# A change to a kernel

A Trainium2 kernel in raw Bass. Each change is traced through the code before it is run; then its result is given, and at the end why.

## The inputs

From the reference program:

~~~python
D_MODEL = 1024
BATCH = 1
SEQ = 128
DEPTH = 2
DEC_BATCH = 1
DEC_SEQ = 512
PAST_LEN = 128
GRID_W = 64
ROPE_BASE = 10000.0
EPS = 1e-6
Q_BLOCK = 128
DA_HEADS = 4
DA_DH = 64
DA_OUT = DA_HEADS * 2 * DA_DH
MLA_HEADS = 8
MLA_Q_RANK = 256
MLA_KV_RANK = 128
MLA_NOPE = 64
MLA_ROPE = 32
MLA_V = 64
MLA_OUT = MLA_HEADS * MLA_V
SWA_HEADS = 8
SWA_KV_HEADS = 2
SWA_DH = 64
WINDOW = 128
W_BLOCK = 128
SWA_OUT = SWA_HEADS * SWA_DH
IN_SIZES = (DA_OUT, DA_OUT, DA_OUT, MLA_Q_RANK, MLA_KV_RANK, MLA_ROPE,
            SWA_HEADS * SWA_DH, SWA_KV_HEADS * SWA_DH, SWA_KV_HEADS * SWA_DH)
IN_COLS = 3 * DA_OUT + MLA_Q_RANK + MLA_KV_RANK + MLA_ROPE + SWA_HEADS * SWA_DH + 2 * SWA_KV_HEADS * SWA_DH
N_EXPERTS = 16
EXPERT_FF = 1024
CAPACITY_FACTOR = 2
kernel_name = 'hybrid_flow_prefix_diffmla_swa_ec'
~~~

The reference program's inputs, by name, type and shape:

~~~text
x_prompt: float32 [1, 128, 1024]
x_sample: float32 [1, 512, 1024]
cache_da_k: float32 [1, 2, 128, 4, 128]
cache_da_v: float32 [1, 2, 128, 4, 128]
cache_mla_ckv: float32 [1, 2, 128, 128]
cache_mla_krope: float32 [1, 2, 128, 32]
cache_swa_k: float32 [1, 2, 128, 2, 64]
cache_swa_v: float32 [1, 2, 128, 2, 64]
c: float32 [1, 1024]
c_ctx: float32 [1024]
w_ada: float32 [2, 1024, 6144]
b_ada: float32 [2, 6144]
norm1: float32 [2, 1024]
norm2: float32 [2, 1024]
w_in: float32 [2, 1024, 2720]
da_lq1: float32 [2, 64]
da_lk1: float32 [2, 64]
da_lq2: float32 [2, 64]
da_lk2: float32 [2, 64]
da_subln: float32 [2, 128]
mla_q_norm: float32 [2, 256]
mla_w_qb: float32 [2, 256, 768]
mla_kv_norm: float32 [2, 128]
mla_w_kvb: float32 [2, 128, 1024]
swa_sink: float32 [2, 8]
w_gate: float32 [2, 1024, 3072]
w_br_da: float32 [2, 512, 1024]
w_br_mla: float32 [2, 512, 1024]
w_br_swa: float32 [2, 512, 1024]
w_o: float32 [2, 1024, 1024]
w_router: float32 [2, 1024, 16]
w_ff1: float32 [2, 16, 1024, 1024]
w_ff3: float32 [2, 16, 1024, 1024]
w_ff2: float32 [2, 16, 1024, 1024]
final_norm: float32 [1024]
~~~

## The kernel

This version passes the check below. Parts that the changes do not touch are left out, as marked.

~~~python
import math
from contextlib import ExitStack
import numpy as np
import concourse.bass as bass
from concourse import mybir
FP32 = mybir.dt.float32
FP32R = mybir.dt.float32r
ALU = mybir.AluOpType
ACT = mybir.ActivationFunctionType
AX = mybir.AxisListType
P = 128
D = 1024
KT = D // P
DEPTH = 2
NLAT, NPR, NCTX = 512, 128, 128
T = NLAT + NPR
# ... lines 17 to 19 left out
KEYS = NLAT + NCTX + NPR
KEY_TILES = KEYS // P
# ... lines 22 to 24 left out
DA_H, DH = 4, 64
QR, KVR, MROPE, MNOPE, MV, MH = 256, 128, 32, 64, 64, 8
MQ = MNOPE + MROPE
SW_H, SW_KV = 8, 2
BR = 512
IN_COLS = 3 * BR + QR + KVR + MROPE + SW_H * DH + 2 * SW_KV * DH
MLA_AT = 3 * BR
SWQ_AT = MLA_AT + QR + KVR + MROPE
SWK_AT = SWQ_AT + SW_H * DH
SWV_AT = SWK_AT + SW_KV * DH
NE, FF = 16, 1024
CAP_L, CAP_P = 2 * NLAT // NE, 2 * NPR // NE
CAP = CAP_L + CAP_P
PAIRS = NE // 2
SLOTS_P = NE * CAP_P
NEG = -1.0e30
# ... lines 41 to 46 stand in the diff
        out[name] = (at, at + width)
        at += width
    return out, at
CONST, CONST_COLS = _layout([
    ("ident", P), ("swap", P), ("swap32", MROPE), ("ones", P), ("mask", 4 * P),
# ... lines 52 to 55 left out
def shape_constants():
# ... lines 57 to 66 left out
    put("swap32", slice(MNOPE, MQ), swap[:MROPE, :MROPE])
    put("ones", slice(0, P), 1.0)
    before = np.where(p[None, :] >= p[:, None], 0.0, NEG)
    after = np.where(p[None, :] <= p[:, None], 0.0, NEG)
# ... lines 71 to 81 left out
    a64 = angles(DH)
    a64 = np.concatenate([a64, a64])
    a32 = angles(MROPE)
    put("cos64", slice(0, P), np.cos(a64))
    put("sin64", slice(0, P), np.sin(a64))
    put("cos32", slice(MNOPE, MQ), np.cos(a32))
    put("sin32", slice(MNOPE, MQ), np.sin(a32))
# ... lines 89 to 95 left out
def chunk_plan():
    loads, frees, at = [], [], {}
    blocks = iter(range(len(ADA)))
    def block(l, kind, c0, width=512):
        loads.append((l, kind, 0, c0, width))
        loads.append((l, kind, HALF, c0, width))
        return [len(loads) - 2, len(loads) - 1]
    def dense(l, name, kind, c0, width=512):
        at[l, name] = len(loads)
        frees.extend(block(l, kind, c0, width))
# ... lines 106 to 117 left out
    for l in range(DEPTH):
# ... lines 119 to 121 left out
        for name, b in (("da_v", 2), ("da_q", 0), ("da_k", 1)):
            dense(l, name, "in", b * BR)
        gates(l, 0, "br_da")
        dense(l, "mla_in", "in", MLA_AT, QR + KVR + MROPE)
        dense(l, "sw_q", "in", SWQ_AT)
        for kind, width in (("qb", MH * MQ), ("kvb", MH * (MNOPE + MV))):
# ... lines 128 to 131 left out
        dense(l, "sw_kv", "in", SWK_AT, 2 * SW_KV * DH)
# ... lines 133 to 140 left out
    for n in range(len(loads)):
        s = n if n < RING else slots[frees[n - RING]]
# ... lines 143 to 148 left out
CHUNKS, AT, SLOT, USE = chunk_plan()
assert PAIR_CHUNKS % RING == 0
# ... lines 151 to 162 left out
MM, _mm_dense = _turns([
    ("norm1", 1), ("da_v", TT), ("da_q", 4), ("da_k_rot", 12), ("da_s", 2 * DA_N),
    ("da_out", 16), ("mla_in", 10), ("kr_rot", 1), ("mla_v", KEY_TILES),
# ... lines 166 to 182 left out
SW_Q = [MM["mla_in"] + n for n in (4, 6, 8, 9)]
MLA_NORM = [MM["mla_in"] + n for n in (5, 7)]
# ... lines 185 to 188 left out
H_TILES, H_AT = [], {}
def _h_tiles(name, turns, chunks, cols):
    H_AT[name] = len(H_TILES)
    for t_, c_, (c0, width) in zip(turns, chunks, cols):
        H_TILES.append((t_, c_, c0, width))
_four = [(m * P, P) for m in range(4)]
def _gate_chunks(g):
    return [("gate", g, m // 4) for m in range(KT)]
# ... lines 197 to 203 stand in the diff
_h_tiles("sw_gate", [MM["sw_out"] + 2 * m for m in range(KT)], _gate_chunks(2), _four * 2)
H_N = len(H_TILES)
def h_tile(l, q):
    turn, place, c0, width = H_TILES[q]
    return turn, AT[(l, *place)] if len(place) > 1 else AT[l, place[0]], c0, width
# ... lines 209 to 211 left out
UK = HALF // UNITS
# ... lines 213 to 251 left out
def build(nc, a):
    ctx = ExitStack()
    with ctx:
# ... lines 255 to 262 left out
        def rounded(name, host, at, shape):
            return nc.alloc_sbuf_tensor_at(name, shape, FP32R, offset=place[host] + 4 * at)
# ... lines 265 to 270 left out
        ring = [sb(f"ring{i}", [P, HALF, 512]) for i in range(RING)]
        x = sb("x", [P, KT, T])
        h = sb("h", [P, KT, T])
        merged = sb("merged", [P, KT, T])
        tok = merged[:, :, :].rearrange("p k t -> p (k t)").rearrange("p (t c) -> p t c", c=D)
# ... lines 276 to 284 stand in the diff
        const = sb("const", [P, CONST_COLS])
        rows = sb("rows", [NROWS, P])
        cols = sb("cols", [P, NROWS])
        mod = sb("mod", [P, 48, 2])
# ... lines 289 to 292 left out
        bc = sb("bc", [P, 4 * DH + SW_H + 2])
# ... lines 294 to 317 left out
        da_q, da_k = view(0, 4, T), view(2560, 4, KEYS)
# ... lines 319 to 324 left out
        cq, ckv = view(0, 2, T), view(1280, KEYS)
        ml_v = view(2048, KEY_TILES, 512)
        ml_q = [view(5120 + i * T, T) for i in range(2)]
        ml_k = [view(6400 + i * KEYS, KEYS) for i in range(2)]
        ml_o = view(7936, 4, T)
        ml_p = [view(at, T) for at in (10496, 11136, 14912)]
        sw_q, sw_kraw = view(12288, 4, T), view(2560, KEYS)
        sw_k = view(3328, 2, KEYS)
        sw_v = view(4864, KEY_TILES, SW_KV * DH)
        sw_vraw = view(6656, T)
# ... lines 335 to 337 left out
        w_lo = [rounded(f"w_lo{i}", "scratch", 2048 + i * UK * 512, [P, UK, 512]) for i in range(SPLITS)]
        w_hi = [rounded(f"w_hi{i}", "h", i * UK * 512, [P, UK, 512]) for i in range(SPLITS)]
        x_hi = [rounded("xa_hi", "scratch", 6144, [P, KT, CAP]), rounded("xb_hi", "scratch", 7424, [P, KT, P])]
        x_lo = [rounded("xa_lo", "scratch", 6784, [P, KT, CAP]), rounded("xb_lo", "scratch", 8448, [P, KT, P])]
        hid = view(9472, FF)
        hid_hi = [rounded("hida_hi", "h", 2 * CHUNK, [P, KT, P]), rounded("hidb_hi", "merged", 3 * D, [P, KT, P])]
        hid_lo = [rounded("hida_lo", "scratch", 10496, [P, KT, P]), rounded("hidb_lo", "merged", 4 * D, [P, KT, P])]
        ye_hi = rounded("ye_hi", "scratch", 11520, [P, D])
        ye_lo = rounded("ye_lo", "pt", 0, [P, D])
# ... lines 347 to 349 left out
        hot_t = rounded("hot_t", "scratch", 14592, [P, NLAT])
# ... lines 351 to 363 left out
        mm = [ctx.enter_context(nc.psum_tensor(f"mm{i}", [P, 1024], FP32)) for i in range(2)]
        tp = ctx.enter_context(nc.psum_tensor("tp", [P, 1024], FP32))
        oo = [ctx.enter_context(nc.psum_tensor(f"oo{i}", [P, 512], FP32)) for i in range(2)]
        slot_in = [sem(f"slot{i}_in") for i in range(RING)]
        chunks_free = sem("chunks_free")
        mm_full = [sem(f"mm{i}_full") for i in range(2)]
        mm_empty = [sem(f"mm{i}_empty") for i in range(2)]
# ... lines 371 to 397 left out
        h_hi_ready, h_lo_ready = sem("h_hi_ready"), sem("h_lo_ready")
# ... lines 399 to 423 left out
        def wait_mm_empty(eng, l, j, e=None):
            eng.wait_ge(mm_empty[j % 2], mm_count(l, j, e))
        def wait_mm_read(eng, l, j, e=None):
            eng.wait_ge(mm_empty[j % 2], mm_count(l, j, e) + 1)
# ... lines 428 to 448 left out
            before, after = [t - 1] * (t > 0), [t + 1] * (t < LT - 1)
            return before + [t, LT] + after, 0 if before else P
        def sw_slot(u, what, m=0, n=1):
            lo = 10 * (u % 4) + 2 * ("max", "neg", "sum", "sink", "weight").index(what) + m
# ... lines 453 to 458 stand in the diff
        def pair_part(l, e, m):
            return l * LAYER_UNITS + e * PAIR_UNITS + (m + 1)
        def pair_used(l, e, p):
# ... lines 462 to 464 left out
        def ada_plan(l, g):
            begin, copied, turned, kept = [[[] for _ in range(KT)] for _ in range(4)]
            for mb in range(2):
                for i, n in enumerate(gate_blocks(l, g, mb)):
                    for step, table in enumerate((begin, copied, turned, kept)):
# ... lines 470 to 473 left out
        def _(sp):
# ... lines 475 to 477 left out
            def chunk_source(l, kind, k0, c0, width):
# ... lines 479 to 485 left out
                return a[w][l, r0:r0 + HALF * P, c0:c0 + width].rearrange("(k p) c -> p k c", p=P)
            def chunk_target(kind, to, width):
                if kind == "qb":
                    return to[:, :, :].rearrange("p k c -> p (k c)")[:, 0:2 * MH * MQ].rearrange(
                        "p (k c) -> p k c", k=2)
                if kind == "kvb":
                    return to[:, :, :].rearrange("p k c -> p (k c)")[:, 0:MH * (MNOPE + MV)]
                return to[:, :, 0:width]
            for l in range(DEPTH):
# ... lines 495 to 503 left out
                for i, key in enumerate(("da_lq1", "da_lk1", "da_lq2", "da_lk2")):
                    sp.dma_start(bc[:, i * DH:(i + 1) * DH], a[key][l].partition_broadcast(P)).then_inc(small_in, 16)
                sp.dma_start(bc[:, 4 * DH:4 * DH + SW_H], a["swa_sink"][l].partition_broadcast(P)).then_inc(small_in, 16)
                sp.dma_start(bc[:, 4 * DH + SW_H:], a["lam"][l].partition_broadcast(P)).then_inc(small_in, 16)
# ... lines 508 to 511 left out
                def load(i):
                    of, kind, k0, c0, width = CHUNKS[i]
                    sp.wait_ge(chunks_free, i + 1)
                    sp.dma_start(chunk_target(kind, chunk(i), width),
                                 chunk_source(of, kind, k0, c0, width)).then_inc(slot_in[SLOT[i]], 16)
                first = AT["ada", 0] if l == 0 else AT[l, "da_v"]
                for i in range(first, first + RING):
# ... lines 519 to 522 left out
                sp.dma_start(ctx_in[:, KVR + MNOPE:KVR + MQ], a["cache_mla_krope"][0, l]).then_inc(ctx_kin, 16)
# ... lines 524 to 526 left out
                for i in range(first + RING, AT[l, "da_q"]):
# ... lines 528 to 530 left out
                for i in range(max(first + RING, AT[l, "da_q"]), AT[l, "sw_kv"]):
# ... lines 532 to 538 left out
                for n, tiles in enumerate((slice(0, 2), slice(2, KT))):
                    sp.dma_start(x[:, tiles, :], a["x_spill"][:, tiles, :]).then_inc(x_back[n], 16)
                load(AT[l, "pairs"] - 1)
                with sp.Fori(0, PAIRS) as e:
# ... lines 543 to 545 left out
                    for half, blocks in ((0, hidden), (1, hidden), (0, out), (1, out)):
                        for w, c0 in blocks:
                            for k0 in (0, HALF):
                                sp.wait_ge(chunks_free, e * PAIR_CHUNKS + (i + 1))
                                sp.dma_start(chunk(i)[:, :, :],
                                             a[w][l, 2 * e + half, k0 * P:(k0 + HALF) * P, c0:c0 + 512]
                                             .rearrange("(k p) c -> p k c", p=P)).then_inc(slot_in[SLOT[i]], 16)
# ... lines 553 to 560 left out
        def _(pool):
            pool.sem_inc(chunks_free, RING)
# ... lines 563 to 566 left out
            for l in range(DEPTH):
# ... lines 568 to 597 left out
                consumed(MM["mla_in"] + 3, 2)
# ... lines 599 to 610 left out
                for u in range(SW_PAIRS):
                    width = len(sw_tiles(u // SW_P)[0]) * P
                    pool.wait_ge(sw_weight, l * SW_PAIRS + u + 1)
                    for m in range(2):
                        last = pool.tensor_scalar(sw_p[u % 3][m][:, 0:width], sw_p[u % 3][m][:, 0:width],
                                                  sw_slot(u, "weight", m), 1.0, ALU.mult, ALU.mult)
# ... lines 617 to 640 left out
        def _(pe):
# ... lines 642 to 656 left out
            def norm_of_x(l, turn, n):
                pe.wait_ge(sum_ready, n)
                wait_mm_empty(pe, l, turn)
                for lo, hi in ((0, 512), (512, T)):
                    last = pe.matmul(mm[turn % 2][:, lo:hi], ones, tmp[2][:, lo:hi], start=True, stop=True)
                last.then_inc(mm_full[turn % 2], 1)
            def norm_sum(l, turn, sq0, used0, tiles):
                wait_mm_empty(pe, l, turn)
                for k in range(tiles):
                    pe.wait_ge(sq_ready, l * PER_LAYER["sq_ready"] + (sq0 + k + 1))
                    for lo, hi in ((0, 512), (512, T)):
                        last = pe.matmul(mm[turn % 2][:, lo:hi], ones, tmp[k % 2][:, lo:hi],
# ... lines 669 to 673 left out
            def weight(i, k, c0, c1):
                return chunk(i + k // HALF)[:, k % HALF, c0:c1]
            def ada_begin(n):
                if n >= 2:
                    pe.wait_ge(ada_done, n - 1)
                for half in range(2):
                    i = AT["ada", n] + half
                    wait_chunk(pe, i)
                    for kk in range(HALF):
                        last = pe.matmul(oo[n % 2][32 * kk:32 * (kk + 1), 0:512], c_t[:, half * HALF + kk, :],
                                         chunk(i)[:, kk, :], start=(half == 0), stop=(half == 1),
                                         tile_position=(0, 32 * kk))
                last.then_inc(ada_full, 1)
            def ada_turn(n):
                pe.wait_ge(ada_read, n + 1)
                for m in range(4):
                    last = pe.matmul(oo[n % 2][:, 2 * m:2 * m + 2], ada_sum[:, m * P:(m + 1) * P], c_("parts"),
                                     start=(m == 0), stop=(m == 3), skip_group_check=True)
# ... lines 692 to 698 stand in the diff
                    pe.wait_ge(dw_ready, l * 2 * H_N + (u + 1))
                    for kk in range(HALF):
# ... lines 701 to 711 stand in the diff
                for m in range(KT):
                    c = AT[l, "gate", g, m // 4]
                    if m % 4 == 0:
# ... lines 715 to 721 left out
                    product(mm[(j + 1) % 2], lambda k: weight(c + 2, k, m0, m0 + P), lambda k: o_t[:, k, :], 4)\
# ... lines 723 to 727 left out
            def values(l, c, turn, c0, width, before):
                for t in range(TT):
                    j = turn + t
                    wait_mm_empty(pe, l, j)
                    for k in range(KT):
                        if t == 0:
                            before(k)
                        last = pe.matmul(mm[j % 2][:, 0:width], h[:, k, t * P:(t + 1) * P],
                                         weight(c, k, c0, c0 + width), start=(k == 0), stop=(k == KT - 1))
# ... lines 737 to 743 left out
            def latent_keys(t):
                return [(0, 512, 0), (512, T, 512)] if t < LT else [(T, KEYS, 0)]
# ... lines 746 to 753 left out
            for l in range(DEPTH):
# ... lines 755 to 777 left out
                def da_rotate(m):
                    src = da_q[:, m, 0:NLAT] if m < 4 else da_k[:, m - 4, 0:NLAT]
                    j = DA_ROT[m]
                    wait_mm_read(pe, l, MM["da_q"] + m if m < 4 else DA_K[m - 4])
# ... lines 782 to 785 left out
                for m in range(4):
                    da_rotate(m)
                    product_h(l, H_AT["da_k"] + m)
# ... lines 789 to 791 left out
                for m in range(4):
                    last = pe.transpose(tp[:, m * P:(m + 1) * P], da_k[:, m, T:KEYS], ident)
# ... lines 794 to 799 left out
                def da_score(i):
# ... lines 801 to 805 left out
                    for lo, hi, at in pieces:
                        for m in range(2):
                            r = slice(m * DH, (m + 1) * DH)
# ... lines 809 to 844 left out
                pe.transpose(tp[0:MQ, P:2 * P], ctx_in[:, KVR:KVR + MQ], ident).then_inc(t_full, 1)
                wait_chunks(l, AT[l, "mla_in"], 2)
                for m in range(4):
                    product_h(l, H_AT["mla_in"] + m)
                wait_chunks(l, AT[l, "sw_q"], 2)
# ... lines 850 to 856 left out
                wait_mm_read(pe, l, MM["mla_in"] + 3)
# ... lines 858 to 872 left out
                def project_head(hd, piece):
# ... lines 874 to 877 left out
                    if piece == 0:
                        product(mm[j % 2][0:MQ, :], lambda k: wqb[:, k, hd * MQ:(hd + 1) * MQ],
                                lambda k: cq[:, k, :], 2).then_inc(mm_full[j % 2], 1)
# ... lines 881 to 885 left out
                    else:
                        pe.matmul(mm[j % 2][MNOPE:MQ, 0:NLAT], c_("swap32", slice(MNOPE, MQ)),
                                  ml_q[hd % 2][MNOPE:MQ, 0:NLAT], start=True, stop=True).then_inc(mm_full[j % 2], 1)
# ... lines 889 to 892 left out
                pe.transpose(tp[:, P:P + MROPE], ml_k[0][MNOPE:MQ, T:KEYS],
                             ident[MNOPE:MQ, MNOPE:MQ]).then_inc(t_full, 1)
# ... lines 895 to 960 left out
                pe.transpose(tp[:, 0:P], sw_kraw[:, T:KEYS], ident).then_inc(t_full, 1)
# ... lines 962 to 1112 left out
                def job(q, e, last_pair, before=None):
# ... lines 1114 to 1119 left out
                    for c in range(JOB_UNITS):
# ... lines 1121 to 1126 left out
                        for kk in range(UK):
                            k = (c % (2 * UNITS)) * UK + kk
                            for i, (a_, b_) in enumerate(((hi, w_lo), (lo, w_hi), (hi, w_hi))):
                                last = pe.matmul(out[0:rows_, bank:bank + 512], a_[:, k, 0:rows_],
                                                 b_[n % SPLITS][:, kk, :], start=(k == 0 and i == 0),
# ... lines 1132 to 1175 left out
        def _(act):
            def copy(out, in_, scale=1.0):
                return act.activation(out, in_, ACT.Copy, scale=scale)
            def squares(l, tiles, sq0, used0, src):
                for k in range(tiles):
                    if k >= 2:
                        act.wait_ge(sq_used, l * PER_LAYER["sq_used"] + (used0 + k - 1))
                    act.activation(tmp[k % 2][:, :], src(k), ACT.Square).then_inc(sq_ready, 1)
            def squares_of_x(l, sq0, used0, tile_ready):
                for k in range(KT):
# ... lines 1186 to 1188 left out
                    act.activation(tmp[k % 2 if k else 2][:, :], x[:, k, :], ACT.Square).then_inc(sq_ready, 1)
            def first_rstd(l, n):
                act.wait_ge(var_ready, l * PER_LAYER["var_ready"] + (n + 1))
                act.activation(rstd[:, :], tmp[2][:, :], ACT.Ln)
                act.drain()
                act.activation(rstd[:, :], rstd[:, :], ACT.Exp, scale=-0.5).then_inc(r0_ready, 1)
# ... lines 1195 to 1200 left out
            def hi_of_tile(l, q):
                _, c, c0, width = h_tile(l, q)
                for half in range(2):
# ... lines 1204 to 1210 left out
                    copy(dw_hi[u % 2][:, :, 0:width], chunk(c + half)[:, :, c0:c0 + width]).then_inc(dw_hi_ready, 1)
# ... lines 1212 to 1216 left out
            def gates(l, g, turn, turned, q0):
                _, copied, _, _ = ada_plan(l, g)
                for m in range(KT):
                    j = turn + 2 * m
                    for n in copied[m]:
                        ada_copy(n)
                    if q0 + m + 1 < H_N:
                        hi_of_tile(l, q0 + m + 1)
# ... lines 1225 to 1231 stand in the diff
                act.wait_ge(nm_ready, l * NM_LAYER + (i + 1))
                wait_mm_full(act, l, j)
                act.activation(out, mm[j % 2][:, 0:width], ACT.Exp, bias=stat[:, sum_at:sum_at + 1],
                               accum_out=stat[:, sum_at + 16:sum_at + 17])
            for l in range(DEPTH):
                act.wait_ge(cols_ready, l + 1)
                if l == 0:
                    lo, hi = ROWS["c"][0], ROWS["c_ctx"][1]
                    act.activation(silu_t[:, :], cols[:, lo:hi], ACT.Exp, scale=-1.0).then_inc(silu_e, 1)
                act.wait_ge(lam_e, l + 1)
                act.activation(lam[:, 2:4], lam[:, 0:2], ACT.Exp).then_inc(lam_e_done, 1)
# ... lines 1243 to 1252 left out
                wait_t_full(act, l, TR["da_ctx"])
                copy(da_k[:, :, NLAT:T], tp[:, 0:512].rearrange("p (m t) -> p m t", m=4)).then_inc(t_empty, 1)
                hi_of_tile(l, 0)
# ... lines 1256 to 1262 stand in the diff
                    copy(da_v[:, t if t < LT else PRT + 1, :], mm[j % 2][:, 0:512]).then_inc(mm_empty[j % 2], 1)
                for m in range(4):
# ... lines 1265 to 1278 stand in the diff
                copy(new_out[:, :], tp[:, 0:512]).then_inc(t_empty, 1)
                wait_t_read(act, l, TR["da_new"])
                act.dma_start(a["new_da_k"][0, l].rearrange("t h d -> t (h d)"), new_out[:, :]).then_inc(new_sent, 16)
# ... lines 1282 to 1284 left out
                def turn_out_da(t):
                    wait_t_full(act, l, TR["da"] + DA_TO[t])
                    copy(da_q[:, :, t * P:(t + 1) * P], tp[:, 0:512].rearrange("p (m t) -> p m t", m=4),
                         lam[:, 7:8]).then_inc(t_empty, 1)
                def da_exps(i):
                    maps, _ = da_maps(i)
                    for m in range(2):
                        wait_mm_read(act, l, MM["da_s"] + 2 * i + m)
                        act.activation(maps[m], maps[m], ACT.Exp, bias=da_slot(i, "neg", m), scale=-1.0,
# ... lines 1294 to 1306 left out
                act.activation(da_r0, da_r0, ACT.Exp, scale=-0.5).then_inc(rs_done, 1)
# ... lines 1308 to 1310 left out
                wait_t_full(act, l, TR["mla_ctx"])
                copy(ckv[:, NLAT:T], tp[:, 0:P])
                copy(ml_k[0][MNOPE:MQ, NLAT:T], tp[MNOPE:MQ, P:2 * P]).then_inc(t_empty, 1)
                for m in range(2):
# ... lines 1315 to 1331 stand in the diff
                    j = SW_Q[m]
# ... lines 1333 to 1339 stand in the diff
                act.activation(tmp[0][:, 0:NLAT], ckv[:, 0:NLAT], ACT.Square)
                act.activation(tmp[0][:, NLAT:T], ckv[:, T:KEYS], ACT.Square).then_inc(sq_ready, 1)
                sw_q_in(1)
                first_rstd(l, 2)
                sw_q_in(2)
                sw_q_in(3)
                for t in range(KEY_TILES):
                    j = MM["mla_v"] + t
                    wait_mm_full(act, l, j)
                    copy(ml_v[:, t, :], mm[j % 2][:, 0:512]).then_inc(mm_empty[j % 2], 1)
                wait_t_full(act, l, TR["mla_new"])
                act.wait_ge(new_sent, l * NEW_STORES * 16 + 16)
                copy(new_out[:, 0:P + MROPE], tp[:, 0:P + MROPE]).then_inc(t_empty, 1)
                wait_t_read(act, l, TR["mla_new"])
                act.dma_start(a["new_mla_ckv"][0, l], new_out[:, 0:P]).then_inc(new_sent, 16)
                act.dma_start(a["new_mla_krope"][0, l], new_out[:, P:P + MROPE]).then_inc(new_sent, 16)
                def head_in(hd, piece):
                    j = mla_prep(hd, piece)
                    wait_mm_full(act, l, j)
                    if piece == 0:
                        copy(ml_q[hd % 2][0:MQ, :], mm[j % 2][0:MQ, 0:T], MQ ** -0.5).then_inc(mm_empty[j % 2], 1)
                    else:
                        copy(ml_k[hd % 2][0:MNOPE, :], mm[j % 2][0:MNOPE, 0:KEYS]).then_inc(mm_empty[j % 2], 1)
# ... lines 1363 to 1368 left out
                for s in range(MLA_N + 2):
                    if s < MLA_N:
# ... lines 1371 to 1377 left out
                        act.sem_inc(mm_empty[j % 2], 1)
# ... lines 1379 to 1382 left out
                gates(l, 1, MM["mla_out"], lambda: None, H_AT["mla_gate"])
                act.wait_ge(merged_ready, l * 3 + 2)
                wait_t_full(act, l, TR["sw_ctx"])
                copy(sw_kraw[:, NLAT:T], tp[:, 0:P]).then_inc(t_empty, 1)
# ... lines 1387 to 1397 stand in the diff
                wait_t_read(act, l, TR["sw_vt"])
                act.dma_start(a["new_swa_v"][0, l].rearrange("t h d -> t (h d)"), sw_v[:, PRT + 1, :]).then_inc(v_sent, 16)
                wait_t_full(act, l, TR["sw_new"])
                act.wait_ge(new_sent, l * NEW_STORES * 16 + 48)
# ... lines 1402 to 1404 left out
                def sw_exps(u):
                    width = len(sw_tiles(u // SW_P)[0]) * P
                    j = MM["sw_s"] + u
                    for m in range(2):
                        act.wait_ge(nm_ready, l * NM_LAYER + (MLA_N + 2 * u + m + 1))
                        act.activation(sw_p[u % 3][m][:, 0:width], mm[j % 2][:, m * 512:m * 512 + width], ACT.Exp,
                                       bias=sw_slot(u, "neg", m), accum_out=sw_slot(u, "sum", m))
                    act.wait_ge(sw_sink_in, l * SW_PAIRS + u + 1)
                    act.activation(sw_slot(u, "sink", 0, 2), sw_slot(u, "sink", 0, 2), ACT.Exp)
                    act.drain()
                    act.sem_inc(mm_empty[j % 2], 1)
# ... lines 1416 to 1433 left out
                act.activation(aff[:, :, :], aff[:, :, :], ACT.Exp).then_inc(lg_e, 1)
# ... lines 1435 to 1440 left out
                for g in range(2):
                    j = MM["gather_p"] + g
                    wait_mm_full(act, l, j)
                    copy(xe_p[:, 4 * g:4 * g + 4, :],
                         mm[j % 2][:, :].rearrange("p (k s) -> p k s", k=4)).then_inc(mm_empty[j % 2], 1)
                wait_t_full(act, l, TR["hot_p"])
                copy(hotw_pt.rearrange("p g s -> p (g s)"), tp[:, 0:2 * P]).then_inc(t_empty, 1)
                def hi_of_chunk(n, e, last_pair=False):
                    i = AT[l, "pairs"] + n
                    for u in range(UNITS):
# ... lines 1451 to 1459 left out
                        copy(w_hi[m % SPLITS][:, :, :], chunk(i)[:, u * UK:(u + 1) * UK, :])\
# ... lines 1461 to 1471 left out
                def silu(q, e, last_pair):
# ... lines 1473 to 1475 left out
                    act.activation(tmp[q % 2][0:rows_, 0:512], mm[j % 2][0:rows_, 0:512], ACT.Silu)\
# ... lines 1477 to 1542 left out
        def _(dve):
            def tt(out, in0, in1, op):
                return dve.tensor_tensor(out, in0, in1, op)
# ... lines 1546 to 1552 left out
            def refine_rstd(l, turn, n, width):
                wait_mm_full(dve, l, turn)
                ts(tmp[2][:, :], mm[turn % 2][:, 0:T], 1.0 / width, ALU.mult, EPS, ALU.add).then_inc(var_ready, 1)
                dve.drain()
                dve.sem_inc(mm_empty[turn % 2], 1)
                dve.wait_ge(r0_ready, l * PER_LAYER["r0_ready"] + (n + 1))
                tt(tmp[2][:, :], tmp[2][:, :], rstd[:, :], ALU.mult)
                dve.drain()
                tt(tmp[2][:, :], tmp[2][:, :], rstd[:, :], ALU.mult)
                dve.drain()
                ts(tmp[2][:, :], tmp[2][:, :], -0.5, ALU.mult, 1.5, ALU.add)
                dve.drain()
                tt(rstd[:, :], rstd[:, :], tmp[2][:, :], ALU.mult)
                dve.drain()
            def add_squares(l, k, sq0):
                dve.wait_ge(sq_ready, l * PER_LAYER["sq_ready"] + (sq0 + k + 1))
                tt(tmp[2][:, :], tmp[2][:, :], tmp[k % 2][:, :], ALU.add).then_inc(sq_used, 1)
# ... lines 1570 to 1578 left out
            def rope(l, j, dst, rows_, cos, sin, t_):
                wait_mm_full(dve, l, j)
                tt(t_[rows_, 0:NLAT], mm[j % 2][rows_, 0:NLAT], sin, ALU.mult).then_inc(mm_empty[j % 2], 1)
                tt(dst, dst, cos, ALU.mult)
                dve.drain()
                return tt(dst, dst, t_[rows_, 0:NLAT], ALU.add)
            def lo_of_tile(l, q):
                _, c, c0, width = h_tile(l, q)
# ... lines 1587 to 1593 stand in the diff
                row = (ROWS["b_next"] if ADA[n][0] > 0 and b < ADA_FIRST else ROWS["b_ada"])[0] + 4 * b
                dve.wait_ge(ada_turned, n + 1)
                tt(mod[:, 4 * b:4 * b + 4, :], oo[n % 2][:, 0:8].rearrange("p (m g) -> p m g", g=2),
                   cols[:, row:row + 4].unsqueeze(2).to_broadcast([P, 4, 2]), ALU.add).then_inc(ada_done, 1)
# ... lines 1598 to 1602 left out
            def merge(l, g, turn, first, q0):
                _, _, _, kept = ada_plan(l, g)
                for m in range(KT):
                    t_ = tmp[m % 2]
# ... lines 1607 to 1617 left out
                    if first:
                        tt(merged[:, m, :], mm[j % 2][:, 0:T], t_[:, :], ALU.mult)
                    else:
                        tt(t_[:, :], mm[j % 2][:, 0:T], t_[:, :], ALU.mult)
                        dve.drain()
                        tt(merged[:, m, :], merged[:, m, :], t_[:, :], ALU.add)
                    dve.drain()
                    dve.sem_inc(mm_empty[j % 2], 1)
# ... lines 1626 to 1640 left out
            for l in range(DEPTH):
# ... lines 1642 to 1646 left out
                if l == 0:
# ... lines 1648 to 1653 left out
                    for g, name in enumerate(("c", "c_ctx")):
                        lo, hi = ROWS[name]
                        last = tt(c_t[:, :, g], silu_t[:, g * KT:(g + 1) * KT], cols[:, lo:hi], ALU.mult)
                    last.then_inc(silu_ready, 1)
                tt(bc[:, 0:DH], bc[:, 0:DH], bc[:, DH:2 * DH], ALU.mult)
                tt(bc[:, 2 * DH:3 * DH], bc[:, 2 * DH:3 * DH], bc[:, 3 * DH:4 * DH], ALU.mult)
                dve.drain()
                dve.tensor_reduce(lam[:, 0:2], bc[:, 0:4 * DH].rearrange("p (g d) -> p g d", g=2)[:, :, 0:DH],
                                  AX.X, ALU.add).then_inc(lam_e, 1)
                dve.wait_ge(lam_e_done, l + 1)
                tt(lam[:, 4:5], lam[:, 3:4], lam[:, 2:3], ALU.subtract)
                dve.drain()
                tt(lam[:, 5:6], lam[:, 4:5], bc[:, 4 * DH + SW_H:4 * DH + SW_H + 1], ALU.subtract)
                tt(lam[:, 7:8], col("subln"), bc[:, 4 * DH + SW_H + 1:4 * DH + SW_H + 2], ALU.mult)
# ... lines 1668 to 1677 left out
                make_gain(0, "norm1")
                scale_h(0)
                dve.wait_ge(x_spilled, l * 16 + 16)
                lo_of_tile(l, 0)
# ... lines 1682 to 1688 stand in the diff
                for m in range(8):
                    dst = da_q[:, m, 0:NLAT] if m < 4 else da_k[:, m - 4, 0:NLAT]
                    last = rope(l, DA_ROT[m], dst, slice(0, P), c_("cos64"), c_("sin64"), tmp[m % 2])
                    if m < 3:
                        lo_of_tile(l, H_AT["da_k"] + m + 1)
                last.then_inc(da_roped, 1)
                def da_maxima(i):
                    maps, width = da_maps(i)
                    zero = const[:, CONST["mask"][0] + P:CONST["mask"][0] + P + 1].to_broadcast([P, width])
                    for m in range(2):
# ... lines 1699 to 1704 left out
                        dve.tensor_tensor_reduce(out=maps[m], in0=mm[j % 2][:, 0:width], in1=zero, op0=ALU.add,
                                                 op1=ALU.min, scale=-1.0, scalar=-NEG, accum_out=da_slot(i, "neg", m))
                        dve.drain()
                        dve.sem_inc(mm_empty[j % 2], 1)
# ... lines 1709 to 1722 left out
                def da_sum(t):
                    dve.wait_ge(da_squared, l * TT + t + 1)
                    dve.tensor_reduce(da_ss[:, DA_H * t:DA_H * (t + 1)],
                                      tmp[t % 2][:, 0:512].rearrange("p (h d) -> p h d", h=DA_H), AX.X, ALU.add)
# ... lines 1727 to 1741 left out
                tt(da_ss, da_ss, da_r0, ALU.mult)
                dve.drain()
                tt(da_ss, da_ss, da_r0, ALU.mult)
# ... lines 1745 to 1747 left out
                tt(da_r0, da_r0, da_ss, ALU.mult)
                dve.drain()
                for t in range(TT):
                    o_ = da_o[:, t, :].rearrange("p (h d) -> p h d", h=DA_H)
                    r_ = da_r0[:, t * DA_H:(t + 1) * DA_H]
                    tt(o_, o_, r_.unsqueeze(2).to_broadcast([P, DA_H, P]), ALU.mult).then_inc(o_ready, 1)
                merge(l, 0, MM["da_out"], True, H_AT["da_gate"])
                for q in range(1, 6):
                    lo_of_tile(l, H_AT["mla_in"] + q)
                refine_rstd(l, MLA_NORM[0], 1, QR)
                for m in range(2):
                    last = stt(cq[:, m, :], cq[:, m, :], col("q_norm", m), rstd[:, :], ALU.mult, ALU.mult)
                last.then_inc(c_normed, 1)
                dve.drain()
                lo_of_tile(l, H_AT["sw_q"] + 2)
                refine_rstd(l, MLA_NORM[1], 2, KVR)
                lo_of_tile(l, H_AT["sw_q"] + 3)
                stt(ckv[:, 0:NLAT], ckv[:, 0:NLAT], col("kv_norm"), rstd[:, 0:NLAT], ALU.mult, ALU.mult)
                stt(ckv[:, T:KEYS], ckv[:, T:KEYS], col("kv_norm"), rstd[:, NLAT:T], ALU.mult, ALU.mult)\
                    .then_inc(c_normed, 1)
                r32 = slice(MNOPE, MQ)
                wait_t_read(dve, l, TR["mla_ctx"])
                rope(l, MM["kr_rot"], ml_k[0][r32, 0:NLAT], r32, c_("cos32", r32), c_("sin32", r32),
                     tmp[MM["kr_rot"] % 2])
                dve.drain()
                dve.tensor_copy(ml_k[1][r32, :], ml_k[0][r32, :]).then_inc(kr_ready, 1)
                def rope_head(hd, part):
                    j = mla_prep(hd, 2)
                    t_, q_ = tmp[j % 2][r32, 0:NLAT], ml_q[hd % 2][r32, 0:NLAT]
                    if part == 0:
                        wait_mm_full(dve, l, j)
                        tt(t_, mm[j % 2][r32, 0:NLAT], c_("sin32", r32), ALU.mult).then_inc(mm_empty[j % 2], 1)
                    else:
                        tt(q_, q_, c_("cos32", r32), ALU.mult)
                        dve.drain()
                        tt(q_, q_, t_, ALU.add).then_inc(mq_roped, 1)
# ... lines 1784 to 1833 left out
                def sw_maxima(u):
# ... lines 1835 to 1840 left out
                    for m in range(2):
                        s_ = mm[j % 2][:, m * 512:m * 512 + width]
                        dve.tensor_tensor_reduce(out=s_, in0=s_, in1=const[:, lo:lo + width], op0=ALU.add, op1=ALU.max,
                                                 scale=1.0, scalar=NEG, accum_out=sw_slot(u, "max", m))
# ... lines 1845 to 1851 left out
                def sw_weights(u):
# ... lines 1853 to 1855 left out
                    dve.reciprocal(sw_slot(u, "weight", 0, 2), sw_slot(u, "weight", 0, 2)).then_inc(sw_weight, 1)
# ... lines 1857 to 1860 left out
                def sw_keep(u):
# ... lines 1862 to 1864 left out
                    dve.tensor_copy(sw_q[:, p, t * P:(t + 1) * P], oo[o % 2][:, 0:P]).then_inc(o_empty[o % 2], 1)
# ... lines 1866 to 1878 left out
                for m in range(KT):
# ... lines 1880 to 1886 left out
                    last.then_inc(mm_empty[j % 2], 1)
# ... lines 1888 to 1899 left out
                dve.tensor_copy(lgt_e[e16, :], mm[j % 2][e16, 0:T]).then_inc(mm_empty[j % 2], 1)
# ... lines 1901 to 1967 left out
                def outputs(q, e, last_pair):
# ... lines 1969 to 1972 left out
                    stt(ye_lo[rows_, :], mm[j % 2][rows_, :], aff_slot[rows_, :], f(ye_hi[rows_, :]),
                        ALU.mult, ALU.subtract).then_inc(mm_empty[j % 2], 1)
# ... lines 1975 to 1977 left out
                def lo_of_chunk(n, e, before=None):
                    i = AT[l, "pairs"] + n
                    for u in range(UNITS):
# ... lines 1981 to 1984 left out
                        tt(w_lo[m % SPLITS][:, :, :], chunk(i)[:, u * UK:(u + 1) * UK, :],
                           f(w_hi[m % SPLITS][:, :, :]), ALU.subtract).then_inc(w_ready, 1)
# ... lines 1987 to 2002 left out
                def hidden(q, e, last_pair):
# ... lines 2004 to 2007 left out
                    tt(hid[0:rows_, n * 512:(n + 1) * 512], mm[j % 2][0:rows_, 512:1024], tmp[n][0:rows_, 0:512],
                       ALU.mult).then_inc(mm_empty[j % 2], 1)
                    dve.drain()
                    dve.sem_inc(hid_ready, 1)
                def lo_of_hidden(q, e):
# ... lines 2013 to 2015 left out
                    tt(hid_lo[q // 2][:, 4 * n:4 * n + 4, 0:rows_],
                       tp[:, 0:512].rearrange("p (k s) -> p k s", k=4)[:, :, 0:rows_],
                       f(hid_hi[q // 2][:, 4 * n:4 * n + 4, 0:rows_]), ALU.subtract).then_inc(t_empty, 1)
# ... lines 2019 to 2114 left out
~~~

## The check

Each version is built for the chip and then run in the instruction-level simulator with its race detector on. The run must end, and the outputs must be finite and agree with the reference within bounds. A version can fail by a data race, a semaphore race, a deadlock, NaN or inf, wrong values, a read of memory that it has not written, or a refusal by the build. The simulator fills memory that was never written with NaN and refuses most reads of bytes that still belong to an earlier tile.

## Change 1, to the kernel above

~~~diff
--- before.py
+++ after.py
@@ -41,6 +41,8 @@
 RING = 6
 HALF = 4
 CHUNK = HALF * 512
+H_AT0 = 192
+HALVES = ((0, T // 2), (T // 2, T))
 def _layout(parts):
     at, out = 0, {}
     for name, width in parts:
@@ -197,7 +199,7 @@
 _h_tiles("da_q", [MM["da_q"] + m for m in range(4)], [("da_q",)] * 4, _four)
 _h_tiles("da_k", DA_K, [("da_k",)] * 4, _four)
 _h_tiles("da_gate", [MM["da_out"] + 2 * m for m in range(KT)], _gate_chunks(0), _four * 2)
-_h_tiles("mla_in", [MM["mla_in"] + m for m in range(4)], [("mla_in",)] * 4, _four[:3] + [(3 * P - MNOPE, MQ)])
+_h_tiles("mla_in", [MM["mla_in"] + m for m in range(4)], [("mla_in",)] * 4, _four[:3] + [(3 * P, MROPE)])
 _h_tiles("sw_q", SW_Q, [("sw_q",)] * 4, _four)
 _h_tiles("mla_gate", [MM["mla_out"] + 2 * m for m in range(KT)], _gate_chunks(1), _four * 2)
 _h_tiles("sw_kv", [SW_K, SW_V], [("sw_kv",)] * 2, _four[:2])
@@ -276,9 +278,9 @@
         SCRATCH = 15872
         scratch = sb("scratch", [P, SCRATCH])
         pt = sb("pt", [P, 2, T])
-        h_hi = rounded("h_hi", "x", 0, [P, KT, NLAT])
+        h_hi = rounded("h_hi", "x", 0, [P, KT, T])
         h_lo = rounded("h_lo", "h", 0, [P, KT, T])
-        dw_lo = [rounded(f"dw_lo{i}", "x", KT * NLAT + i * HALF * P, [P, HALF, P]) for i in range(2)]
+        ring_lo = [rounded(f"ring_lo{i}", f"ring{i}", 0, [P, HALF, 512]) for i in range(RING)]
         dw_hi = [rounded(f"dw_hi{i}", "pt", i * HALF * P, [P, HALF, P]) for i in range(2)]
         tmp = [sb(f"tmp{i}", [P, T]) for i in range(3)]
         rstd = tmp_r = sb("rstd", [P, T])
@@ -453,6 +455,10 @@
             return stat[:, lo:lo + n]
         def chunk(i):
             return ring[SLOT[i]]
+        def chunk_lo(i):
+            return ring_lo[SLOT[i]]
+        def h_out(j):
+            return mm[j % 2][:, H_AT0:H_AT0 + T]
         def wait_chunk(eng, i, e=None):
             n = USE[i] if e is None else USE[i] + e * (PAIR_CHUNKS // RING)
             eng.wait_ge(slot_in[SLOT[i]], 16 * n)
@@ -692,7 +698,7 @@
                 last.then_inc(ada_turned, 1)
             def product_h(l, q, before=None):
                 j, c, c0, width = h_tile(l, q)
-                out = mm[j % 2]
+                out = h_out(j)
                 wait_mm_empty(pe, l, j)
                 for half in range(2):
                     u = 2 * q + half
@@ -701,11 +707,11 @@
                         k = half * HALF + kk
                         if before is not None:
                             before(k)
-                        for i, (w_, h_) in enumerate(((dw_lo, h_hi), (dw_hi, h_lo), (dw_hi, h_hi))):
-                            pe.matmul(out[0:width, 0:NLAT], w_[u % 2][:, kk, 0:width], h_[:, k, 0:NLAT],
-                                      start=(k == 0 and i == 0), stop=(k == KT - 1 and i == 2))
-                        last = pe.matmul(out[0:width, NLAT:T], weight(c, k, c0, c0 + width), h[:, k, NLAT:T],
-                                         start=(k == 0), stop=(k == KT - 1))
+                        w_hi_, w_lo_ = dw_hi[u % 2][:, kk, 0:width], chunk_lo(c + half)[:, kk, c0:c0 + width]
+                        for i, (w_, h_) in enumerate(((w_lo_, h_hi), (w_hi_, h_lo), (w_hi_, h_hi))):
+                            for lo, hi in HALVES:
+                                last = pe.matmul(out[0:width, lo:hi], w_, h_[:, k, lo:hi],
+                                                 start=(k == 0 and i == 0), stop=(k == KT - 1 and i == 2))
                     last.then_inc(mm_full[j % 2] if half else dw_used, 1)
             def branch_out(l, g, turn, o_t, turned, q0):
                 begin, _, ada_turns, _ = ada_plan(l, g)
@@ -1225,7 +1231,7 @@
                     wait_mm_full(act, l, j)
                     if m >= 2:
                         wait_mm_read(act, l, j - 3)
-                    act.activation(tmp[m % 2][:, :], mm[j % 2][:, 0:T], ACT.Exp, scale=-1.0).then_inc(mm_empty[j % 2], 1)
+                    act.activation(tmp[m % 2][:, :], h_out(j), ACT.Exp, scale=-1.0).then_inc(mm_empty[j % 2], 1)
                     if m == 0:
                         turned()
             def exps(l, i, j, out, width, sum_at):
@@ -1256,7 +1262,7 @@
                 act.drain()
                 act.wait_ge(x_spilled, l * 16 + 16)
                 for k in range(KT):
-                    copy(h_hi[:, k, :], h[:, k, 0:NLAT]).then_inc(h_hi_ready, 1)
+                    copy(h_hi[:, k, :], h[:, k, :]).then_inc(h_hi_ready, 1)
                 for t in range(TT):
                     j = MM["da_v"] + t
                     wait_mm_full(act, l, j)
@@ -1265,14 +1271,14 @@
                     j = MM["da_q"] + m
                     hi_of_tile(l, m + 1)
                     wait_mm_full(act, l, j)
-                    copy(da_q[:, m, :], mm[j % 2][:, 0:T], DH ** -0.5).then_inc(mm_empty[j % 2], 1)
+                    copy(da_q[:, m, :], h_out(j), DH ** -0.5).then_inc(mm_empty[j % 2], 1)
                 for m in range(4):
                     j = DA_K[m]
                     if m < 3:
                         hi_of_tile(l, 4 + m + 1)
                     wait_mm_full(act, l, j)
-                    copy(da_k[:, m, 0:NLAT], mm[j % 2][:, 0:NLAT])
-                    copy(da_k[:, m, T:KEYS], mm[j % 2][:, NLAT:T]).then_inc(mm_empty[j % 2], 1)
+                    copy(da_k[:, m, 0:NLAT], h_out(j)[:, 0:NLAT])
+                    copy(da_k[:, m, T:KEYS], h_out(j)[:, NLAT:T]).then_inc(mm_empty[j % 2], 1)
                 wait_mm_read(act, l, MM["da_v"] + TT - 1)
                 act.dma_start(a["new_da_v"][0, l].rearrange("t h d -> t (h d)"), da_v[:, PRT + 1, :]).then_inc(v_sent, 16)
                 wait_t_full(act, l, TR["da_new"])
@@ -1315,17 +1321,17 @@
                     j = MM["mla_in"] + m
                     hi_of_tile(l, H_AT["mla_in"] + m + 1)
                     wait_mm_full(act, l, j)
-                    copy(cq[:, m, :], mm[j % 2][:, 0:T]).then_inc(mm_empty[j % 2], 1)
+                    copy(cq[:, m, :], h_out(j)).then_inc(mm_empty[j % 2], 1)
                 j = MM["mla_in"] + 2
                 hi_of_tile(l, H_AT["mla_in"] + 3)
                 wait_mm_full(act, l, j)
-                copy(ckv[:, 0:NLAT], mm[j % 2][:, 0:NLAT])
-                copy(ckv[:, T:KEYS], mm[j % 2][:, NLAT:T]).then_inc(mm_empty[j % 2], 1)
+                copy(ckv[:, 0:NLAT], h_out(j)[:, 0:NLAT])
+                copy(ckv[:, T:KEYS], h_out(j)[:, NLAT:T]).then_inc(mm_empty[j % 2], 1)
                 j = MM["mla_in"] + 3
                 hi_of_tile(l, H_AT["sw_q"])
                 wait_mm_full(act, l, j)
-                copy(ml_k[0][MNOPE:MQ, 0:NLAT], mm[j % 2][MNOPE:MQ, 0:NLAT])
-                copy(ml_k[0][MNOPE:MQ, T:KEYS], mm[j % 2][MNOPE:MQ, NLAT:T]).then_inc(mm_empty[j % 2], 1)
+                copy(ml_k[0][MNOPE:MQ, 0:NLAT], h_out(j)[0:MROPE, 0:NLAT])
+                copy(ml_k[0][MNOPE:MQ, T:KEYS], h_out(j)[0:MROPE, NLAT:T]).then_inc(mm_empty[j % 2], 1)
                 act.drain()
                 squares(l, 2, KT, KT - 1, lambda k: cq[:, k, :])
                 def sw_q_in(m):
@@ -1333,7 +1339,7 @@
                     if m < 3:
                         hi_of_tile(l, H_AT["sw_q"] + m + 1)
                     wait_mm_full(act, l, j)
-                    copy(sw_q[:, m, :], mm[j % 2][:, 0:T], DH ** -0.5).then_inc(mm_empty[j % 2], 1)
+                    copy(sw_q[:, m, :], h_out(j), DH ** -0.5).then_inc(mm_empty[j % 2], 1)
                 sw_q_in(0)
                 first_rstd(l, 1)
                 act.wait_ge(c_normed, l * 2 + 1)
@@ -1387,11 +1393,11 @@
                 j = SW_K
                 hi_of_tile(l, H_AT["sw_kv"] + 1)
                 wait_mm_full(act, l, j)
-                copy(sw_kraw[:, 0:NLAT], mm[j % 2][:, 0:NLAT])
-                copy(sw_kraw[:, T:KEYS], mm[j % 2][:, NLAT:T]).then_inc(mm_empty[j % 2], 1)
+                copy(sw_kraw[:, 0:NLAT], h_out(j)[:, 0:NLAT])
+                copy(sw_kraw[:, T:KEYS], h_out(j)[:, NLAT:T]).then_inc(mm_empty[j % 2], 1)
                 j = SW_V
                 wait_mm_full(act, l, j)
-                copy(sw_vraw, mm[j % 2][:, 0:T]).then_inc(mm_empty[j % 2], 1)
+                copy(sw_vraw, h_out(j)).then_inc(mm_empty[j % 2], 1)
                 wait_t_full(act, l, TR["sw_vt"])
                 copy(sw_v[:, 0:LT, :], tp[:, 0:NLAT].rearrange("p (t c) -> p t c", c=P))
                 copy(sw_v[:, PRT + 1, :], tp[:, NLAT:T]).then_inc(t_empty, 1)
@@ -1587,7 +1593,7 @@
                 for half in range(2):
                     u = 2 * q + half
                     dve.wait_ge(dw_hi_ready, l * 2 * H_N + (u + 1))
-                    tt(dw_lo[u % 2][:, :, 0:width], chunk(c + half)[:, :, c0:c0 + width],
+                    tt(chunk_lo(c + half)[:, :, c0:c0 + width], chunk(c + half)[:, :, c0:c0 + width],
                        dw_hi[u % 2][:, :, 0:width].bitcast(FP32), ALU.subtract).then_inc(dw_ready, 1)
             def ada_keep(n):
                 b = ADA[n][1]
@@ -1682,7 +1688,7 @@
                 wait_mm_full(dve, l, MM["da_v"] + TT - 1)
                 for k in range(KT):
                     dve.wait_ge(h_hi_ready, l * KT + (k + 1))
-                    tt(h_lo[:, k, 0:NLAT], h[:, k, 0:NLAT], h_hi[:, k, :].bitcast(FP32), ALU.subtract)\
+                    tt(h_lo[:, k, :], h[:, k, :], h_hi[:, k, :].bitcast(FP32), ALU.subtract)\
                         .then_inc(h_lo_ready, 1)
                 for q in range(1, 5):
                     lo_of_tile(l, q)
~~~

### Trace

1. The diff, hunk by hunk.
- `H_AT0 = 192`, `HALVES = ((0, 320), (320, 640))`, with T = 640.
- The fourth `mla_in` tile goes from (c0 320, width 96) to (c0 384, width 32).
- `h_hi` grows to [P, 8, 640] over `x`. `dw_lo` is removed. `ring_lo{i}` is an FP32R alias of `ring{i}`.
- `chunk_lo(i)` is new. `h_out(j)` is `mm[j % 2][:, 192:832]`.
- `product_h` writes `h_out(j)`. Each k has three FP32R products over both halves, the low weight comes from `chunk_lo`, and the fp32 matmul on `h[:, k, NLAT:T]` is gone.
- ScalarE readers of `product_h` turns move to `h_out(j)`. The `h_hi` copy covers all 640 columns.
- The `ml_k[0][64:96]` copies read PSUM partitions 0:32.
- `lo_of_tile` writes its result over the ring columns it reads.
- The `h_lo` subtract covers all 640 columns of `h`, in place.

2. PSUM banks. `mm[i]` is [P, 1024] fp32, two banks of 512 columns. `out[:, 0:320]` is mm columns 192..511, bank 0. `out[:, 320:640]` is columns 512..831, bank 1. Neither matmul crosses a bank.

3. Accumulation. At k = 0, i = 0, both halves carry `start=True`. The Trainium skill, "PSUM — Partial Sum Buffer", states that such a matmul clears the written-bits only of the bank that holds its output, so the second start leaves the first group alone. Each bank takes 8 × 3 = 24 matmuls, with `stop` at k = 7, i = 2. For width 32 only quadrant 0 is written, and only partitions 0:32 are read.

4. PE semaphores. `last.then_inc(mm_full[j % 2] if half else dw_used, 1)` still fires once per half, on the final matmul. The Trainium skill, "TensorE: Matmul & The Clock Gate", states that matmuls finish in program order, so the increment covers the earlier ones. No count changes.

5. Space. `x` holds 8 × 640 = 5120 words and `h_hi` now takes exactly 5120. `dw_lo` took words 4096..5119 of `x` and is gone, so nothing overlaps. `ring_lo` adds no bytes. The writer of `h_hi` keeps `act.wait_ge(x_spilled, l * 16 + 16)` in front of it.

6. Why did the fourth `mla_in` tile change? The `mla_in` chunk is 256 + 128 + 32 = 416 wide. The old tile 3 covered columns 320:416 and overlapped tile 2 (256:384). With the low part written in place, that overlap would have split already-lowered values. The new tiles are 0:128, 128:256, 256:384, 384:416, all disjoint. Columns 384:416 are the rope key, which formerly landed on partitions 64:96 (column 320 + 64) and now lands on 0:32. The copy reads `h_out(j)[0:MROPE]` and writes `ml_k[0][64:96]`: 32 partitions each, both starting on a quadrant boundary. The Trainium skill does not say whether ScalarE's input and output may start on different partitions; each operand takes its partitions from its own dim 0. This stays a small build risk.

7. In-place low weights: does anyone read the original columns afterwards? For tile q, half 0, u = 2q: ScalarE copies `chunk(c + half)[:, :, c0:c0 + width]` into `dw_hi[0]` and increments `dw_hi_ready`. VectorE waits for `l * 2 * H_N + u + 1`, then overwrites those columns. The ScalarE read is complete by then. PE waits `dw_ready` at the same count before reading `chunk_lo`. For q = 0, the counts are 1 and 2. H_N = 4 + 4 + 8 + 4 + 4 + 8 + 2 + 8 = 42, so the last tile of layer 1 waits for 84 + 84 = 168. Each tile has its own columns: gate tiles use `m // 4` for the chunk and `_four * 2` for the columns. `sw_kv` uses 0:128 and 128:256, and `sw_vraw` comes from `product_h`, so `values` is not seen reading that chunk. The branch weights `weight(c + 2, ...)` are other chunks. The removed matmul was the only raw reader of these columns on PE.

8. Ring reload against the new VectorE write. The next DMA into the slot waits on `chunks_free`. Before the change, VectorE already read the chunk in `lo_of_tile`; that access precedes `dw_ready`, the PE matmuls, `mm_full`, the PSUM read and `mm_empty`. The visible release is `consumed(MM["mla_in"] + 3, 2)`, keyed on the turn of the last tile. The body of `consumed` is left out. By the turn it names, the release follows the VectorE write of u = 2q + 1 and the PE reads of `chunk_lo`. The removal of `dw_lo` drops no wait: `lo_of_tile` had only the `dw_hi_ready` wait inside its loop.

9. Name of the bytes. PE reads `ring_lo` columns `c0:c0 + width`, all four kk, which VectorE wrote under that name in the same unit. After reload, DMA writes `ring{i}` and readers of `chunk` read that name. The next `chunk_lo` read is again preceded by its own write. ScalarE's `hi_of_tile` for tile q + 1 reads other columns of the same slot under the name `ring`, which the DMA wrote and which the alias write does not touch. `rounded` looks up `place[f"ring{i}"]`; the lines filling `place` are left out, and `x`, `h`, `pt` come from the same `sb` helper.

10. `h_lo` over `h[:, k, 512:640]`. These prompt columns were raw until now. Who reads raw `h` after the overwrite? `values` for `da_v` reads `h[:, k, t * P:(t + 1) * P]` for t = 0..4, including 512:640 at t = 4. VectorE waits `wait_mm_full(dve, l, MM["da_v"] + TT - 1)`, the t = 4 turn, so all five turns have completed. ScalarE's read of `h[:, k, :]` is closed by `h_hi_ready` at `l * KT + k + 1`, 1..8 in layer 0. The old `product_h` read of `h[:, k, NLAT:T]` is removed. Other printed callers of raw `h` in the attention phase do not appear; `mla_v` follows from `ckv`. PE's wait on `h_lo_ready` is passed through `before(k)` in left-out lines, and the increment still comes once per k.

11. Readers of the moved output. The `H_TILES` groups are da_q, da_k, three gates, mla_in, sw_q, sw_kv. The diff moves the readers of da_q, da_k, the gate `Exp`, cq, ckv, `ml_k`, sw_q, sw_kraw and sw_vraw: all of them. In `merge`, `mm[j % 2][:, 0:T]` could be a missed gate reader. The gate tile sits at turn + 2m, is emptied by ScalarE, and the branch `product(mm[(j + 1) % 2], ...)` is the turn that `merge` multiplies by `t_` and empties itself. That product is unchanged at columns 0:640. The line setting `j` in `merge` is left out.

12. Bank sharing. Both banks of an `mm` buffer were already in use at 0:640, and the guard is per buffer through `mm_full` and `mm_empty`.

13. Values. Prompt tokens now use lo·hi + hi·lo + hi·hi, the scheme the latent tokens use. Only the lo·lo term is dropped, a second-order error. FP32R outputs start at byte 768 and byte 2048 and have even length 320.

14. Weighing. No fault is found on the printed lines. The riskiest new access is the in-place write of `chunk_lo` over the ring, closed by `dve.wait_ge(dw_hi_ready, ...)` before it, by `dw_ready` after it, and by the disjoint `mla_in` tile. The remaining risks are the partition-shifted ScalarE copy and the width-32 FP32R matmul at build. The forecast is a pass.

Verdict before the run: it passes the check (chance of passing: 72 in 100).

### Result

The version passed the check. It also gave the right result on a Trainium2 chip.

## Why change 1 passed

A near version read memory that it had not written, or went out of bounds:

~~~text
RuntimeError: Attempt to read data for sbuf tensor ring3_52 (id: 10) accessed memory that's potentially conflicting with
  - ring_lo3_65 (line 266, 
~~~

From that version to this one:

~~~diff
--- before.py
+++ after.py
@@ -200,5 +200,5 @@
 _h_tiles("da_k", DA_K, [("da_k",)] * 4, _four)
 _h_tiles("da_gate", [MM["da_out"] + 2 * m for m in range(KT)], _gate_chunks(0), _four * 2)
-_h_tiles("mla_in", [MM["mla_in"] + m for m in range(4)], [("mla_in",)] * 4, _four[:3] + [(3 * P - MNOPE, MQ)])
+_h_tiles("mla_in", [MM["mla_in"] + m for m in range(4)], [("mla_in",)] * 4, _four[:3] + [(3 * P, MROPE)])
 _h_tiles("sw_q", SW_Q, [("sw_q",)] * 4, _four)
 _h_tiles("mla_gate", [MM["mla_out"] + 2 * m for m in range(KT)], _gate_chunks(1), _four * 2)
@@ -1331,6 +1331,6 @@
                 hi_of_tile(l, H_AT["sw_q"])
                 wait_mm_full(act, l, j)
-                copy(ml_k[0][MNOPE:MQ, 0:NLAT], h_out(j)[MNOPE:MQ, 0:NLAT])
-                copy(ml_k[0][MNOPE:MQ, T:KEYS], h_out(j)[MNOPE:MQ, NLAT:T]).then_inc(mm_empty[j % 2], 1)
+                copy(ml_k[0][MNOPE:MQ, 0:NLAT], h_out(j)[0:MROPE, 0:NLAT])
+                copy(ml_k[0][MNOPE:MQ, T:KEYS], h_out(j)[0:MROPE, NLAT:T]).then_inc(mm_empty[j % 2], 1)
                 act.drain()
                 squares(l, 2, KT, KT - 1, lambda k: cq[:, k, :])
~~~

The riskiest new access is `lo_of_tile` writing the low weights over the ring, as `chunk_lo(c + half)[:, :, c0:c0 + width]`. After that write, those columns belong to `ring_lo{i}`. The deciding rule comes from the code: no later tile may read those columns through `chunk`, so the tiles of one chunk must be disjoint.

The line that keeps this true is `_four[:3] + [(3 * P, MROPE)]`. It cuts the 416 columns of `mla_in` into 0:128, 128:256, 256:384 and 384:416.

The near version kept `(3 * P - MNOPE, MQ)`, which is columns 320:416 and shares 320:384 with the third tile. ScalarE's `hi_of_tile` copy for the fourth tile reads those columns under the ring's name, while VectorE's subtract for the third tile writes them under the alias. That is likely the pair in the message, which names only `ring3_52` and `ring_lo3_65`.

On the chip the 64 shared columns would feed output partitions 0:64, which the near version's copy of `h_out(j)[MNOPE:MQ, ...]` does not read. Harm there: not run. The kernel before the change had the same overlap, and it was safe because the low part went to the separate `dw_lo` and the ring stayed raw.

With the narrower tile the rope key lands on partitions 0:32, so the two `ml_k[0]` copies read `h_out(j)[0:MROPE, ...]`.

The trace in hindsight. Step 6 decided the forecast: it found the old overlap of 320:416 with 256:384 and showed the new tiles disjoint, the line that separates the near version from this one. It expected already-lowered values to be split; the message shows a refused read under the ring's name instead, the risk that step 9 tested.

Steps 8 (`consumed`), 9 (`place`), 10 (`before(k)`) and 11 (`j` in `merge`) rested on left-out lines. The pass in the check and the right result on the chip settle these, and also the two doubts of step 14: the ScalarE copy from partitions 0:32 to 64:96 and the width-32 FP32R matmul.

To carry over. When a change writes a result in place over its source under an alias, list the column range of every tile cut from that buffer and check that no later tile reads, under the old name, columns that an earlier tile has overwritten. An overlap that was harmless while the result went to a separate buffer needs a fresh look.
